# A change to a kernel

A Trainium2 kernel in Tile. Each change is traced through the code before it is run; then its result is given, and at the end why.

## The inputs

From the reference program:

~~~python
D_MODEL = 1024
BATCH = 1
SEQ = 1024
DEPTH = 1
CTX_LEN = 256
GRID_W = 64
D_CONV = 1024
CONV_W = 3
N_HEADS = 8
DK = 64
DV = 128
D_MLSTM = N_HEADS * DV
D_FF = 4 * D_MODEL
CHUNK = 128
N_DIR = 2
N_BRANCH = 2
EPS = 1e-6
STATE_SPLITS = (N_HEADS * DK, D_MLSTM, N_DIR * N_HEADS, N_DIR * N_HEADS)
REST_SPLITS = (N_HEADS * DK, D_MLSTM, D_CONV, D_CONV, D_CONV, N_BRANCH * D_MODEL)
COL_SPLITS = STATE_SPLITS + REST_SPLITS
D_IN = sum(COL_SPLITS)
N_STATE_COLS = sum(STATE_SPLITS)
COL_OFFSETS = tuple(np.cumsum(COL_SPLITS)[:-1].tolist())
STATE_OFFSETS = tuple(np.cumsum(STATE_SPLITS)[:-1].tolist())
F_GATE_OFFSET = N_HEADS * DK + D_MLSTM + N_DIR * N_HEADS
kernel_name = "hybrid_conv_mlstm_prefix_dit"
_drawn_inputs = setup_inputs
def setup_inputs(seed: int = 0) -> dict:
    key = jax.random.key(seed)
    ks = jax.random.split(key, 20)
    def nrm(k, shape, s):
        return jax.random.normal(k, shape, jnp.float32) * s
    b_in = nrm(ks[7], (DEPTH, D_IN), 0.02)
    b_in = b_in.at[:, F_GATE_OFFSET:F_GATE_OFFSET + N_DIR * N_HEADS].add(
        jnp.tile(jnp.linspace(3.0, 6.0, N_HEADS), N_DIR))
    return {
        "x": nrm(ks[0], (BATCH, SEQ, D_MODEL), 1.0),
        "c": nrm(ks[1], (BATCH, D_MODEL), 1.0),
        "ctx": nrm(ks[2], (BATCH, CTX_LEN, D_MODEL), 1.0),
        "c_ctx": nrm(ks[3], (D_MODEL,), 1.0),
        "w_mod": nrm(ks[4], (DEPTH, D_MODEL, 6 * D_MODEL), 0.5 * D_MODEL ** -0.5),
        "b_mod": nrm(ks[5], (DEPTH, 6 * D_MODEL), 0.02),
        "norm1_w": 1.0 + nrm(ks[6], (DEPTH, D_MODEL), 0.02),
        "w_in": nrm(ks[8], (DEPTH, D_MODEL, D_IN), D_MODEL ** -0.5),
        "b_in": b_in,
        "conv_w": nrm(ks[9], (DEPTH, CONV_W, D_CONV), 0.5),
        "mlstm_norm_w": 1.0 + nrm(ks[10], (DEPTH, D_MLSTM), 0.02),
        "w_conv_out": nrm(ks[11], (DEPTH, D_CONV, D_MODEL), D_CONV ** -0.5),
        "w_mlstm_out": nrm(ks[12], (DEPTH, D_MLSTM, D_MODEL), D_MLSTM ** -0.5),
        "w_out": nrm(ks[13], (DEPTH, D_MODEL, D_MODEL), D_MODEL ** -0.5),
        "norm2_w": 1.0 + nrm(ks[14], (DEPTH, D_MODEL), 0.02),
        "w_ff1": nrm(ks[15], (DEPTH, D_MODEL, D_FF), D_MODEL ** -0.5),
        "w_ff2": nrm(ks[16], (DEPTH, D_FF, D_MODEL), D_FF ** -0.5),
        "final_norm_w": 1.0 + nrm(ks[17], (D_MODEL,), 0.02),
    }
def setup_inputs(seed=0):
    import zlib
    import numpy as np
    out = dict(_drawn_inputs(seed))
    spreads = {}
    factors = {'ctx': 24.792,
     'c_ctx': 27.344,
     'norm1_w': 6.798,
     'mlstm_norm_w': 64.0,
     'norm2_w': 48.784,
     'final_norm_w': 8.045,
     'w_mlstm_out': 3.082}
    for name, (base, spread) in spreads.items():
        noise = np.random.default_rng([zlib.crc32(name.encode()), seed]).standard_normal(out[name].shape)
        drawn = base * np.exp(spread * noise) if base else spread * noise
        out[name] = __import__('jax').numpy.asarray(drawn.astype(out[name].dtype))
    for name, factor in factors.items():
        out[name] = (out[name] * factor).astype(out[name].dtype)
    return out
~~~

## The kernel

This version passes the check below. Parts that the changes do not touch are left out, as marked.

~~~python
from contextlib import ExitStack
import concourse.bass as bass
import concourse.tile as tile
from concourse import mybir
from concourse._compat import with_exitstack
F32 = mybir.dt.float32
F32R = mybir.dt.float32r
AF = mybir.ActivationFunctionType
ALU = mybir.AluOpType
PSUM = bass.MemoryType.PSUM
P = 128
D = 1024
KT = 8
T = 1024
TT = 8
NCTX = 2
H = 8
NF = 32
EPS = 1e-6
NPG = 36
NPG2 = 5
PAD_C, PAD_W, PAD_R = 96, 72, 54
PUMP = 1300.0
ORDER = (
    "m3 x2 x1 x3 h3 x0 h2 h0 n2 h1 m2 m0 r1 n3 m1 n0 r0 y1 k0 n1 m7 f0 y0 f1 m4 c0 c1 f2 m5 u0 m6 r2 r3 y2 m8 j0 c2 u1 m9 "
    "w0 f4 r4 f5 y3 w1 l0 u2 m11 y4 z0 m10 j1 m13 z1 f6 f3 c3 m12 g0 c4 u3 m14 u4 r5 v0 y5 g1 m15 j4 j3 c5 j2 r6 x4 g2 x6 "
    "y6 c6 u5 r7 j5 h4 b0 x7 u6 f7 y7 h7 j6 g3 x8 x5 c7 u7 v1 n7 v2 g4 g5 j7 g6 h6 g7 n4 h5 b1 h8 b2 n6 n5 x9 t1 e0 f15 f11 "
    "f12 h9 u12 n9 t2 u15 f10 u11 s2 f16 u10 f13 t0 s1 f14 s0 j11 t3 j10 n8 u13 u14 f20 f21 f17 j15 s3 j12 u16 u17 j17 u21 "
    "j16 g10 j14 u20 g11 g12 j13 f22 f24 t5 f27 f26 g13 j20 g14 u22 f23 u27 C0 s5 g15 f25 t4 g16 g17 s4 j22 t7 t6 e1 u23 "
# ... lines 30 to 35 stand in the diff
YC = 448
U_K, U_Q, U_O, U_X, U_GC, U_GB, U_MA, U_MB = 0, 4, 8, 16, 24, 32, 40, 48
NUNIT = 56
COLS = {}
_off = 0
for _name, _n in (("unit_b", NUNIT), ("n1", 8), ("n2", 8), ("mn", 8), ("cw", 24), ("bmod", 48), ("c2", 16)):
    COLS[_name] = (_off, _n)
    _off += _n
NCOL = _off
CST = {}
_off = 0
for _name, _n in (("ident", 128), ("mask", 256), ("ones", 128), ("ident2", 128), ("flip", 128), ("dsel", 128), ("t2", 64), ("tri", 256), ("e", 8), ("sel", 16), ("selt", 128), ("selc", 16), ("selct", 32), ("ec", 2), ("comb", 2)):
    if _name == "ident2":
        NCST0 = _off
    CST[_name] = (_off, _n)
    _off += _n
NCST = _off
@with_exitstack
# ... lines 54 to 81 stand in the diff
        return f"{s}_{uid[0]}"
    def page(shape, dt=F32, name="pg"):
        return pg.tile(shape, dt, tag="pg", name=nm(name))
    def half(name):
        return ws.tile([P, 512], F32, tag="half", name=nm(name), bufs=4)
    cols = cpool.tile([P, NCOL + PAD_C], F32, name="cols")[:, :NCOL]
    cst0 = cpool.tile([P, NCST0], F32, name="cst0")
    cst1 = page([P, NCST - NCST0], name="cst1")
    def col(name, i=0, n=1):
        o = COLS[name][0] + i
        return cols[:, o : o + n]
    def C(name):
        o, n = CST[name]
        if o < NCST0:
            return cst0[:, o : o + n]
        return cst1[:, o - NCST0 : o - NCST0 + n]
    ident, flip = C("ident"), C("flip")
    mask = C("mask").rearrange("p (d t) -> p d t", d=2)
    def split(src, hi, lo, eng_hi=None, eng_lo=None, pin=False):
        p, pinned[0] = pinned[0], pinned[0] or pin
        V.tensor_copy(hi, src) if eng_hi is V else A.activation(hi, src, AF.Copy)
        (eng_lo or G).tensor_tensor(lo, src, hi.bitcast(F32), op=ALU.subtract)
        pinned[0] = p
    def load_w_now(src, eng_lo=None, eng_hi=None):
        n = 1024
        st = ws.tile([P, n], F32, tag="wst", name=nm("wst"))
        dma(st, src, pin=False)
        hi = ws.tile([P, n], F32R, tag="whi", name=nm("whi"))
        lo = ws.tile([P, n], F32R, tag="wlo", name=nm("wlo"))
        split(st, hi, lo, eng_hi, eng_lo)
        return hi, lo
    stream, ready = [], []
    def fetch(n=1):
        while stream and len(ready) < n:
            ready.append(load_w_now(*stream.pop(0)))
    def take():
        fetch(1)
        w = ready.pop(0)
# ... lines 120 to 124 left out
    def pump_one():
        if beside:
            for f in beside.pop(0):
                keep(f)()
        while pumps:
# ... lines 130 to 132 left out
            except StopIteration:
                pumps.pop(0)
# ... lines 135 to 139 left out
    def keep(f):
        def call(*a, **kw):
            p, pinned[0] = pinned[0], True
            f(*a, **kw)
            pinned[0] = p
        return call
# ... lines 146 to 150 left out
    wm = ps_es.enter_context(tc.tile_pool(name="wm", bufs=2))
# ... lines 152 to 167 left out
    G.memset(sil32, 0.0)
# ... lines 169 to 173 left out
    def wide(st, eng_hi=None, eng_lo=None):
        hi, lo = page([P, 1024], F32R, "whi"), page([P, 1024], F32R, "wlo")
        split(st, hi, lo, eng_hi, eng_lo, pin=True)
        return hi, lo
    def load_wide(src, **kw):
        st = page([P, 1024], name="wst")
        dma(st, src)
        return wide(st, **kw)
    def load_wide_s(src, **kw):
        st = ws.tile([P, 1024], F32, tag="wst", name=nm("wst"))
        dma(st, src)
        return wide(st, **kw)
    def rstd_of(xt, scratch):
        ss = ws.tile([P, 1], F32, tag="ss", name=nm("ss"))
        keep(A.activation)(scratch, xt, AF.Square, accum_out=ss)
        sd = ws.tile([P, 1], F32, tag="sd", name=nm("sd"))
        A.activation(sd, ss, AF.Sqrt, bias=eps_c, scale=1.0 / D)
# ... lines 191 to 193 left out
    def transposed(tiles, k):
        b = bank(("m0", "o", "m1", "o")[k % 4])
        for j, t in enumerate(tiles):
            PE.transpose(b[:, j * P : (j + 1) * P], xs[t][:, k * P : (k + 1) * P], ident)
# ... lines 198 to 207 left out
    def mod_rows(k):
        b = bank("o")[:, 0:256]
        for n in (2 * k, 2 * k + 1):
            w = loads.pop(n)
            for j in range(4):
                PE.matmul(b[32 * j : 32 * j + 32, :], sil32[:, 4 * (n % 2) + j, :], w[:, j * 256 : j * 256 + 256], start=n % 2 == 0, stop=n % 2 == 1, skip_group_check=True)
        return b
    def mod_cols(k, r):
        for s_ in range(2):
            PE.matmul(mcol[:, 4 * k + 2 * s_ : 4 * k + 2 * s_ + 2], r[:, s_ * P : (s_ + 1) * P], comb, start=True, stop=True)
        V.tensor_tensor(mod1[:, :, :, k], mcol[:, 4 * k : 4 * k + 4].rearrange("p (s v) -> p v s", s=2), bmod1[:, :, k][:, None, :].to_broadcast([P, 2, 2]), op=ALU.add)
        V.tensor_scalar(mod1[:, :, 1, k], mod1[:, :, 1, k], 1.0, col("n1", k), op0=ALU.add, op1=ALU.mult)
    hh_ = [page([P, T], F32R, "hh") for _ in range(KT)]
    hl_ = [page([P, T], F32R, "hl") for _ in range(KT)]
    def modulate(src, hi, sh, sc, i, keep=None):
        tmp = keep if keep is not None else half("mtmp")[:, : src.free_size()]
        if i % 2 and keep is None:
            A.activation(tmp, src, AF.Identity, bias=sh, scale=sc)
        else:
            V.tensor_scalar(tmp, src, sc, sh, op0=ALU.mult, op1=ALU.add)
# ... lines 228 to 230 left out
    def modulate_split(src, hi, lo, sh, sc, i, keep=None):
        tmp = modulate(src, hi, sh, sc, i, keep)
        if hi is not None:
            (G if i % 2 else V).tensor_tensor(lo, tmp, hi.bitcast(F32), op=ALU.subtract)
# ... lines 235 to 237 left out
    def gemm_unit(w, act, rate=1.0):
        o = [bank(), bank()]
        for hf in range(2):
            for k in range(KT):
                for i, (a, b) in enumerate(PASS):
                    PE.matmul(o[hf], w[a][:, k * P : (k + 1) * P], act[b][k][:, hf * 512 : hf * 512 + 512], start=k == 0 and i == 0, stop=k == KT - 1 and i == 2)
                pump(650 * rate)
        return o
    hT = (hh_, hl_)
    def gemm_k(w, act, hf, o, k):
        for i, (a, b) in enumerate(PASS):
            for w_, o_ in zip(w, o):
                PE.matmul(o_, w_[a][:, k * P : (k + 1) * P], act[b][k][:, hf * 512 : hf * 512 + 512], start=k == 0 and i == 0, stop=k == KT - 1 and i == 2)
# ... lines 251 to 269 left out
    def blocks(name, bufs):
        return *[page([P, 7, 129], name=name) for _ in range(2)], wm.tile([P, 2, 129], F32, tag=name + "7", name=nm(name + "7"), bufs=bufs)
# ... lines 272 to 279 left out
    def v_out(p):
        vb = wm.tile([P, 256], F32, tag="vb", name=nm("vb"), bufs=1)
        if p:
            dma(vb, rows_d[0:1, p * 256 : p * 256 + 256].to_broadcast([P, 256]), pin=False)
        va = blocks("va", 2)
        vc = wm.tile([P, 2, 2, 129], F32, tag="vc", name=nm("vc"), bufs=1)
        for t_ in va:
            G.memset(t_[:, :, 128:129], 1.0)
        G.memset(vc[:, :, :, 128:129], 1.0)
# ... lines 289 to 297 left out
    def begin_v(p):
        wts = []
        fetch(2)
        for _ in range(2):
            hi, lo = [w.rearrange("p (k n) -> p k n", n=256) for w in ready.pop(0)]
# ... lines 303 to 305 left out
    def chunk_v(p, c, vs):
        _, _, _, wts, n = vs
        o = bank()
        for k in range(KT):
# ... lines 310 to 314 left out
            for i, (a, b) in enumerate(((0, 0), (0, 1), (1, 0))):
                PE.matmul(o[:, :n], acts[a], wts[k][b], start=k == 0 and i == 0, stop=k == KT - 1 and i == 2)
# ... lines 317 to 319 left out
    def chunk_out(p, c, vs, o):
        va, vc, vb, _, _ = vs
        for hs_, dst in both(va, c) if c < 8 else [(slice(0, 2), vc[:, :, c - 8])]:
            V.tensor_tensor(dst[:, :, 0:128], o[:, 0:256].rearrange("p (h v) -> p h v", h=2)[:, hs_], vb.rearrange("p (h v) -> p h v", h=2)[:, hs_], op=ALU.add)
# ... lines 324 to 335 left out
    def proj_k(p):
# ... lines 337 to 344 left out
        for k in range(KT):
            for i, (a, b) in enumerate(PASS):
                PE.matmul(o[:, :256], w[a][:, k * P : (k + 1) * P], (hch, hcl)[b][k // 4][:, cs_(k)], start=k == 0 and i == 0, stop=k == KT - 1 and i == 2)
# ... lines 348 to 350 left out
    def proj_q(p):
        q2 = [page([P, 2, 512], name="q2") for _ in range(2)]
# ... lines 353 to 365 left out
    def gates():
# ... lines 367 to 369 left out
        sm = [page([P, 1024], name="sm") for _ in range(3)]
# ... lines 371 to 376 left out
        u, v, r, rc, lf = [small(160) for _ in range(5)]
        A.activation(u, f, AF.Abs)
        A.activation(u, u, AF.Exp, scale=-1.0)
        V.tensor_scalar(v, u, 1.0, None, op0=ALU.add)
        V.tensor_scalar(r, v, -1.0, None, op0=ALU.add)
        V.tensor_tensor(r, u, r, op=ALU.subtract)
        V.reciprocal(rc, v)
        V.tensor_tensor(r, r, rc, op=ALU.mult)
        A.activation(v, v, AF.Ln)
        V.tensor_tensor(r, r, v, op=ALU.add)
        V.scalar_tensor_tensor(lf, f, 0.0, r, op0=ALU.min, op1=ALU.subtract)
        yield
        o = bank("u")
        for d in range(2):
            PE.matmul(o[:, d * 64 : d * 64 + 64], tri[:, d], lf[:, d * 64 : d * 64 + 64], start=True, stop=True)
            b0 = 128 + d * 16
            PE.matmul(o[:, b0 : b0 + 16], tri[:, d], lf[:, b0 : b0 + 16], start=True, stop=False)
            here, there = (8, 0) if d == 0 else (0, 8)
            PE.matmul(o[:, b0 + here : b0 + here + 8], ones, lf[:, b0 + there : b0 + there + 8], start=False, stop=True)
        o2 = bank("m0")
        PE.matmul(o2[:, 0:2], lf[:, 0:128], ones[:, 0:2], start=True, stop=True)
        PE.matmul(o2[0:32, 2:4], lf[:, 128:160], ones[:, 0:2], start=True, stop=True)
# ... lines 399 to 407 left out
        PE.matmul(o[:, 0:256], ga[:, 0:128], IF, start=True, stop=True)
        PE.matmul(o[0:32, 256:384], ga[:, 128:160], ident, start=True, stop=True)
# ... lines 410 to 424 left out
        PE.matmul(o[0:16, 0:16], C("sel"), eb, start=True, stop=True)
        PE.matmul(o[0:16, 16:19], C("selc")[0:32], ec[0:32], start=True, stop=True)
# ... lines 427 to 436 left out
        PE.matmul(o[:, 0:8], C("selt")[0:16], mp[0:16, 0:8], start=True, stop=True)
        PE.matmul(o[:, 8:40], ones[0:16], dg[0:16], start=True, stop=True)
        sel, mpr, ne, dec = small(8), small(1), small(1), small(1)
        V.tensor_tensor(sel, o[:, 0:8], E, op=ALU.mult)
        V.tensor_reduce(mpr, sel, axis=mybir.AxisListType.X, op=ALU.add)
# ... lines 442 to 444 left out
        V.tensor_scalar(dg2, ident, ne, None, op0=ALU.mult)
        A.activation(dec, mpr, AF.Exp, bias=ne)
# ... lines 447 to 451 left out
        PE.transpose(o[:, 128:256], q, ident)
        PE.matmul(o[:, 0:128], ones, dg2, start=True, stop=True)
# ... lines 454 to 463 left out
        PE.matmul(o[:, 0:128], ts, flip, start=True, stop=True)
        PE.matmul(o[:, 128:192], flip, ts[:, 64:128], start=True, stop=True)
        PE.matmul(o[:, 192:256], C("dsel"), td, start=True, stop=True)
        V.tensor_copy(nmr[64:128, 0], o[64:128, 0:128])
        A.activation(nmr[:, 1], nmr[:, 0], AF.Exp, bias=mpr)
        dma(nmd.rearrange("i r t -> r i t"), nmr, pin=False)
# ... lines 470 to 475 left out
    for t_ in wqz:
        G.memset(t_, 0.0)
    def mlstm(p, va, vc, kT, kcT, q2):
        h0 = 2 * p
        cs = blocks("cs", 1)
        def weighted_k(src, wk):
            kt_ = bank("u")
            PE.transpose(kt_[:, 0:128], src, ident)
            kw = wm.tile([P, 2, 2, 64], F32, tag="kw", name=nm("kw"))
            V.tensor_tensor(
                kw, kt_[:, 0:128].rearrange("p (h k) -> p h k", h=2)[:, :, None, :].to_broadcast([P, 2, 2, 64]),
                wk.rearrange("p d h -> p h d")[:, :, :, None].to_broadcast([P, 2, 2, 64]), op=ALU.mult)
            return kw.rearrange("p h d k -> p h (d k)")
        kwc = [weighted_k(kcT[:, c * P : (c + 1) * P], wkc[:, :, c, h0 : h0 + 2]) for c in range(2)]
        kw = weighted_k(kT[:, 0:P], gv["wk"][:, :, 0, h0 : h0 + 2])
        uo = bank("o")
        for hh in range(2):
            for c in range(2):
                PE.matmul(uo[:, hh * 129 : hh * 129 + 129], kwc[c][:, hh], vc[:, hh, c, :], start=c == 0, stop=c == 1)
        uv = uo[:, 0:258].rearrange("p (h v) -> p h v", h=2)
        for c, r_ in ((0, slice(0, 64)), (7, slice(64, 128))):
            for hs_, dst in both(cs, c):
                V.tensor_copy(dst[r_], uv[r_, hs_])
        yield
        us = blocks("us", 1)
        for c in range(8):
            kn = weighted_k(kT[:, (c + 1) * P : (c + 2) * P], gv["wk"][:, :, c + 1, h0 : h0 + 2]) if c < 7 else None
            uo = bank("o")
            for hh in range(2):
                PE.matmul(uo[:, hh * 129 : hh * 129 + 129], kw[:, hh], blk(va, c, hh), start=True, stop=True)
            for hs_, dst in both(us, c):
                A.copy(dst, uo[:, 0:258].rearrange("p (h v) -> p h v", h=2)[:, hs_])
            kw = kn
            yield
        def prep(c):
# ... lines 511 to 514 left out
            dma(e, nmv[0, :, c, h0 : h0 + 2, :].unsqueeze(0).to_broadcast([P, 2, 2, 128]), pin=False)
            w = wm.tile([P, 2, 128], F32, tag="w", name=nm("w"))
            for d in range(2):
                dma(w[d * 64 : d * 64 + 64], nmv[1, d : d + 1, c, h0 : h0 + 2, :].to_broadcast([64, 2, 128]), pin=False)
# ... lines 519 to 523 left out
            for d in range(2):
                ds_ = slice(d * 64, d * 64 + 64)
                G.tensor_tensor(wz[ds_, :, d, :], w[ds_], q2[c // 4][ds_, :, (c % 4) * P : (c % 4) * P + P], op=ALU.mult)
            return e, wz
        def scores(c, e):
            sd = []
            mt = bank(("m0", "m1")[c % 2])
            PE.matmul(mt[:, 0:256], kT[:, c * P : (c + 1) * P], qzz[0][:, c % 2].rearrange("p h t -> p (h t)"), start=True, stop=True)
            for hh in range(2):
                sdt = wm.tile([P, 2, 128], F32, tag="sdt", name=nm("sdt"), bufs=3)
                keep(V.tensor_tensor)(sdt, mt[:, None, hh * P : hh * P + P].to_broadcast([P, 2, 128]), e[:, :, hh], op=ALU.mult)
                sd.append(sdt)
# ... lines 536 to 546 left out
        hs = [page([P, 8, 128], name="hs") for _ in range(2)]
        ssq = wm.tile([P, 2, 8], F32, tag="ssq", name=nm("ssq"), bufs=2)
        for c in range(8):
# ... lines 550 to 552 left out
            for hh in range(2):
                ot = bank("o")
                for d in range(2):
                    os_ = ot[:, d * 129 : d * 129 + 129]
                    PE.matmul(os_, sd[hh][:, d], blk(va, c, hh), start=True, stop=False)
                    PE.matmul(os_, wz[:, hh, d, :], blk(cs, c, hh), start=False, stop=True)
                ots.append(ot)
            if c < 7:
                sd = scores(c + 1, pr[c + 1][0])
            if c < 6:
                pr.append(prep(c + 2))
# ... lines 564 to 576 left out
        A.activation(ssq, ssq, AF.Sqrt, bias=eps_c, scale=1.0 / 128)
        V.reciprocal(ssq, ssq)
        for hh in range(2):
            h = h0 + hh
            hT_ = hs[hh].rearrange("p c v -> p (c v)")
            for c0 in range(0, 8, 4):
                for c in range(c0, c0 + 4):
                    G.tensor_scalar(hs[hh][:, c, :], hs[hh][:, c, :], ssq[:, hh, c : c + 1], None, op0=ALU.mult) if c % 2 else A.activation(hs[hh][:, c, :], hs[hh][:, c, :], AF.Copy, scale=ssq[:, hh, c : c + 1])
                yield
                b = bank("u")
                for c in range(c0, c0 + 4):
                    PE.transpose(b[:, (c - c0) * P : (c - c0 + 1) * P], hs[hh][:, c, :], ident)
# ... lines 589 to 594 left out
    q20 = [page([P, 2, 512], name="q2") for _ in range(2)]
# ... lines 596 to 599 left out
    def feat(g, k):
        v, sl = (0, slice(g * 512, g * 512 + 512)) if g < 2 else (1, cs_(k))
        hi, lo = (hh_[k], hl_[k]) if g < 2 else (hch[k // 4], hcl[k // 4])
# ... lines 603 to 609 left out
        A.activation(xh, xs[t], AF.Square, accum_out=ss)
        sd = ws.tile([P, 1], F32, tag="sd", name=nm("sd"))
        A.activation(sd, ss, AF.Sqrt, bias=eps_c, scale=1.0 / D)
        made["h", t] = xh, sd
    def hat(t):
        xh, sd = made.pop(("h", t))
        rs = ws.tile([P, 1], F32, tag="rs", name=nm("rs"))
        V.reciprocal(rs, sd)
        V.tensor_scalar(xh, xs[t], rs, None, op0=ALU.mult)
        xs[t] = xh
    def item(i):
# ... lines 621 to 624 left out
        elif op in "bz":
            lows.pop((op, n), int)()
        elif op == "r":
            made[op, n] = mod_rows(n)
        elif op == "y":
            r = half("mrow")[:, 0:256]
            V.tensor_copy(r, made.pop(("r", n)))
            made[op, n] = r
        elif op == "c":
            mod_cols(n, made.pop(("y", n)))
# ... lines 635 to 640 left out
        elif op == "f":
            if n == 20:
                for h_ in (hch, hcl):
                    h_ += [page([P, 1024], F32R, "hc") for _ in range(2)]
            made[op, n] = transposed(TILES[g], k)
        elif op == "u":
            hi, _, sh, sc = feat(g, k)
            made[op, n] = modulate(made.pop(("f", n)), hi, sh, sc, k)
        elif op == "j":
            hi, lo, _, _ = feat(g, k)
            (G if k % 2 else V).tensor_tensor(lo, made.pop(("u", n)), hi.bitcast(F32), op=ALU.subtract)
        elif op == "w":
# ... lines 653 to 657 left out
            wkq.append((hi, lo))
# ... lines 659 to 665 left out
        elif op == "v":
            wv0.extend(load_v0(n))
        elif op == "t":
            made[op, n] = chunk_v(0, n, vs0)
        elif op == "s":
            chunk_out(0, n, vs0, made.pop(("t", n)))
# ... lines 672 to 679 left out
    pinned[0] = True
    for i in ORDER.split():
        item(i)
    pinned[0] = False
    pumps.append(gates())
    qzz.append(half("qzz").rearrange("p (i h t) -> p i h t", i=2, h=2))
    G.memset(qzz[0], 0.0)
    kT, kcT = proj_k(0)
    pumps.append(mlstm(0, *vs0[:2], kT, kcT, q20))
    for p in range(1, 4):
# ... lines 690 to 692 left out
        pumps.append(mlstm(p, va, vc, kT, kcT, q2))
    L, R = slice(0, 512), slice(512, 1024)
    homes = {}
    def home(n_, i, n, make, dt=F32, shape=(P, 1024)):
        if (n_, i % n) not in homes:
            homes[n_, i % n] = make(list(shape), dt, n_)
# ... lines 699 to 707 left out
        V.tensor_tensor(o, a, b, op=ALU.subtract)
    def add(o, a, b):
        V.tensor_tensor(o, a, b, op=ALU.add)
    def quads(name, n):
        return [dpool.tile([n, P, w], F32, name=f"{name}{i}") for i, w in enumerate((512, 1024, 1024, 1024))]
    class Pairs:
        FACTOR = {1: ("a", 0, "B11"), 2: ("a", 4, "B21"), 3: ("s34", 4, "B22"), 4: ("d", 0, "T4"), 5: ("s12", 0, "T1"), 6: ("s12", 4, "T2"), 7: ("s34", 0, "T3")}
        def __init__(self, pre, n, rows, ops, early, e11, u4, e22, e12, e21, post):
            self.pre, self.n, self.rows, self.ops, self.early = pre, n, rows, ops, early
            self.e11, self.u4, self.e22, self.e12, self.e21, self.post = e11, u4, e22, e12, e21, post
            self.raw, self.aw, self.us, self.xb, self.wb, self.vb = {}, {}, {}, {}, {}, {}
        def home(self, n_, *a, **kw):
            return home(self.pre + n_, *a, **kw)
        def load_row(self, p, i, own=False):
# ... lines 722 to 725 left out
            dma(st, self.rows(p)[i], pin=pinned[0])
            self.raw.setdefault(p, []).append(st)
# ... lines 728 to 730 left out
        def first_row(self, p):
            hi, lo = [self.home(t_, p, 2, lambda s_, d_, _: in_ws(s_, d_, t_), F32R) if p >= self.early else page([P, 1024], F32R, t_) for t_ in ("whi", "wlo")]
            split(self.raw[p][0], hi, lo, eng_lo=V)
            self.aw[p, "a"] = hi, lo
        def second_block(self, p):
            c = self.raw[p][1]
            t = self.home("a22", p, 2, page, F32R, (P, 2, 512)) if p else page([P, 2, 512], F32R, "a22")
            split(c[:, R], t[:, 0], t[:, 1], eng_lo=V)
            self.aw[p, "d"] = t[:, 0], t[:, 1]
        def sums(self, p):
            a, c = self.raw.pop(p)
# ... lines 742 to 746 left out
        def sums_row(self, p, i):
# ... lines 748 to 752 left out
            split(self.aw[p, "f"][i], hi, lo, eng_lo=V)
# ... lines 754 to 757 left out
        def product(self, p, m, o, more=False):
            n_, k0, b_ = self.FACTOR[m]
            w = self.aw[p, n_]
            for k in range(4):
                for i, (a, b) in enumerate(PASS):
                    keep(PE.matmul)(o, w[a][:, (k0 + k) * P : (k0 + k + 1) * P], self.ops[b_, k][b], start=not more and k == 0 and i == 0, stop=k == 3 and i == 2, skip_group_check=True)
# ... lines 764 to 768 left out
        def m2(self, p):
            self.product(p, 2, self.xb[p], more=True)
            self.e11(p, self.xb.pop(p))
# ... lines 772 to 777 left out
            self.product(p, 7, self.wb[p])
        def m5(self, p):
            z = fbank()
            self.product(p, 5, z)
            u4 = self.u4(p)
            add(u4, z, self.us[p])
            self.e22(p, self.wb[p], u4)
            if p in self.vb:
                self.e12(p, self.vb.pop(p))
        def m3(self, p):
            v = fbank()
            self.product(p, 3, v)
            if p in self.wb:
                self.e12(p, v)
            else:
                self.vb[p] = v
        def m4(self, p):
# ... lines 795 to 802 stand in the diff
                self.m1(p)
                if p == self.early:
                    self.end_d(p - 1)
                self.post(p - 1)
                self.m6(p)
                each(p)
                if n:
                    self.first_row(n)
                    self.second_block(n)
                    if n + 1 < self.n:
                        self.load_pair(n + 1)
                self.m2(p)
                if n:
                    self.sums(n)
                if n is None and last:
                    last()
                self.m7(p)
                each(p)
                self.m5(p)
                if n:
                    self.sums_row(n, 0)
                self.m3(p)
                each(p)
                if n:
                    self.sums_row(n, 1)
                self.m4(p)
# ... lines 829 to 839 left out
    def o_unit(h):
# ... lines 841 to 851 left out
        else:
            right_rows(bq, h - 4, first_rows.pop(h - 4), r, *[page([P, T], name="bsum") for _ in range(2)])
    hops = {}
    for k in range(4):
        hops["B11", k] = hh_[k][:, L], hl_[k][:, L]
        hops["B21", k] = hh_[4 + k][:, L], hl_[4 + k][:, L]
        hops["B22", k] = hh_[4 + k][:, R], hl_[4 + k][:, R]
        hops["T1", k] = hh_[k][:, R], hl_[k][:, R]
    GATES = [(U_MB, 0), (U_O, 2), (U_MB, 1), (U_O, 3), (U_MB, 2), (U_MB, 3)] + [(U_MA, j) for j in range(4)]
    HPAIRS = GATES + [(u, j) for j in range(4) for u in (U_X, U_GC, U_GB)]
    ROWS = "Hx Ha Ha Ha Ha Hx Ha Hx Ha Hx".split()
    sgd = {u: dpool.tile([KT, P, D], F32, name=f"sg{u}") for u in (U_MB, U_MA)}
    hrow, hu4 = {}, {}
    def hb(p, i):
        u, j = HPAIRS[p]
        return col("unit_b", u + j + 4 * i)
    def rows_of(p, i):
        u = HPAIRS[p][0]
        n_ = ROWS[p] if p < len(GATES) else "Hx" if u in (U_X, U_GC) else "Ha"
        return home(n_, i, 2, page)
    def times(dst, o, b):
        V.scalar_tensor_tensor(dst, o, b, dst, op0=ALU.add, op1=ALU.mult)
    def h11(p, o):
        u, c = HPAIRS[p][0], rows_of(p, 0)
# ... lines 876 to 881 left out
    def hu4_(p):
        hu4[p] = half("u4") if HPAIRS[p][0] in (U_GC, U_GB) else rows_of(p, 0)[:, R]
        return hu4[p]
    def h22(p, w, u4):
        u, d = HPAIRS[p][0], rows_of(p, 1)
# ... lines 887 to 894 left out
    def h12(p, v):
        u, j = HPAIRS[p]
        c, u4 = rows_of(p, 0), hu4.pop(p)
# ... lines 898 to 907 left out
    def h21(p, w, u2):
        u, j = HPAIRS[p]
# ... lines 910 to 920 left out
    def hpost(p):
        u, j = HPAIRS[p]
# ... lines 923 to 929 left out
                V.scalar_tensor_tensor(av[:, :, 0:63], xv[:, :, 1:64], col("cw", 16 + n), av[:, :, 0:63], op0=ALU.mult, op1=ALU.add)
        elif u == U_O:
            c, d, f12, f34 = [home(n_, i, 2, page) for n_ in ("Ha", "Hx") for i in range(2)]
            for r, t_ in ((c, f12), (d, f34)):
                V.tensor_tensor(r, r, t_, op=ALU.mult)
            right_rows(bq, j, c, d, f12, f34)
        elif u == U_GB:
            right_rows(aq, j, home("Ha", 0, 2, page), home("Ha", 1, 2, page), home("Hx", 0, 2, page), home("Hx", 1, 2, page))
    HE = 1
    hp = Pairs("H", len(HPAIRS), lambda p: [w_unit[HPAIRS[p][0] + HPAIRS[p][1] + 4 * i] for i in range(2)], hops, HE, h11, hu4_, h22, h12, h21, hpost)
    ft = {}
    def f_(i, k):
        return ft[i][k // 2][:, k % 2, :]
    def join(i, k0, s):
        def first(k):
            if k == 0:
# ... lines 946 to 952 stand in the diff
            if (i, k) not in hops:
                hi, lo = page([P, 2, 512], F32R, "oh"), page([P, 2, 512], F32R, "ol")
                for j in range(2):
                    hops[i, k + j] = hi[:, j, :], lo[:, j, :]
            split(f_(f, k), *hops[i, k], eng_lo=V)
    joins = join("B22", 4, R) + join("B12", 0, R) + join("B11", 0, L)
    beside += [[] for _ in range(BESIDE)]
    for n_ in range(len(joins) + 2):
        beside.append([f for f in (joins[n_][0] if n_ < len(joins) else None, joins[n_ - 2][1] if n_ >= 2 else None) if f])
    beside += [[] for _ in range(8)]
    at = BESIDE + 11
    for k in range(4):
# ... lines 965 to 970 stand in the diff
                hp.load_row(0, i, own=True)
            hp.first_row(0)
            hp.second_block(0)
            hp.sums(0)
        o_unit(h)
    while beside:
# ... lines 977 to 982 stand in the diff
    pg2 = ctx.enter_context(tc.tile_pool(name="pg2", bufs=NPG2))
    def page2(shape, dt=F32, name="pg2"):
        return pg2.tile(shape, dt, tag="pg2", name=nm(name))
    m2 = cpool.tile([P, 4, 8], F32, name="m2")
    ones_c = cpool.tile([P, 2], F32, name="ones_c")
    V.memset(ones_c, 1.0)
    def mod_rest():
        acc = page2([P, D], name="macc")
        st = in_mst([P, D], F32, "mst")
        for s in range(4):
            for k in range(KT):
                dma(st, w_mod[k * P : (k + 1) * P, s * D : (s + 1) * D])
                yield
                if k == 0:
                    V.tensor_scalar(acc, st, sil[:, k, 0:1], None, op0=ALU.mult)
                else:
                    V.scalar_tensor_tensor(acc, st, sil[:, k, 0:1], acc, op0=ALU.mult, op1=ALU.add)
            yield
            b = fbank()
            for k in range(KT):
                PE.matmul(b[:, 2 * k : 2 * k + 2], acc[:, k * P : (k + 1) * P], ones_c, start=True, stop=True)
            V.tensor_tensor(m2[:, s], b[:, 0 : 2 * KT : 2], col("bmod", 16 + 8 * s, 8), op=ALU.add)
            if s == 2:
                V.scalar_tensor_tensor(m2[:, 2], m2[:, 2], 1.0, col("n2", 0, 8), op0=ALU.add, op1=ALU.mult)
    def grow(s, bs):
        g = page([P, D], name="grow")
        for hf in range(2):
            for k in range(4):
# ... lines 1011 to 1022 stand in the diff
        fturn[0] += 1
        return fb[(fturn[0] - 1) % 8]
    hp.load_pair(1)
    hp.m1(0)
    hp.m3(0)
    h_operand("T2", "B22")
    hp.m2(0)
    hp.m7(0)
    h_operand("T1", "B12")
    hp.m6(0)
    for k in range(4):
        sub(f_("B21", k), f_("B21", k), f_("B22", k))
    hp.m5(0)
    h_operand("T4", "B21")
    hp.first_row(1)
    hp.second_block(1)
    hp.sums(1)
    hp.sums_row(1, 0)
    hp.load_pair(2)
    hp.m4(0)
    hp.sums_row(1, 1)
    pumps.append(mod_rest())
    def each(p):
        if p > HE and HPAIRS[p][0] not in (U_GB, U_O):
            pump_one()
        if HPAIRS[p][0] == U_O and p not in hrow:
            hrow[p] = [home("Hx", i, 2, page) for i in range(2)]
            for i in range(2):
                dma(hrow[p][i], hsd[HPAIRS[p][1] + 4 * i])
        if p == len(HPAIRS) - 2:
# ... lines 1053 to 1059 left out
    def ring(n_, i, dt, n=4):
        return home("2" + n_, i, n, lambda s_, d_, _: (in_ws if i % n < 2 else page)(s_, d_, n_), dt)
    def gw(k, i):
        return home(f"Gw{i}", k, 4, page)
    def g_gather(i):
        g, m, k = gsteps[i]
        w, q, _ = gemms[g]
# ... lines 1067 to 1074 left out
        l_ = {1: a[:, L], 6: st[:, L], 2: b[:, L], 7: a[:, L], 5: a[:, R], 4: b[:, R], 3: b[:, L]}[m]
        if m == 6:
            sub(a[:, L], a[:, L], a[:, R])
            sub(st[:, L], b[:, R], a[:, L])
        elif m == 7:
            sub(b[:, L], b[:, L], b[:, R])
            add(b[:, L], b[:, L], a[:, L])
        elif m == 5:
            add(a[:, R], a[:, R], b[:, R])
        gst[i] = l_, st[:, R]
    def g_prepare(i):
        hi, lo = ring("whi", i, F32R), ring("wlo", i, F32R)
        for src, s in zip(gst.pop(i), (L, R)):
            split(src, hi[:, s], lo[:, s], eng_lo=V)
        gmade[i] = hi, lo
    def g_first():
        for i in range(AHEAD):
# ... lines 1092 to 1098 stand in the diff
    gate = {}
    t2 = [None] * KT
    Mp = {}
    def gated(g, n, s, first):
        t = gate[g, n][:, s]
        st_ = [first] if first else []
        if g:
            st_.append(lambda: add(t2[n][:, s], t2[n][:, s], t))
        return st_
    def joined(hf, n):
        if (hf, n // 2) not in Mp:
            Mp[hf, n // 2] = page([P, 2, 512], F32R, "Mh"), page([P, 2, 512], F32R, "Ml")
        hi, lo = Mp[hf, n // 2]
        split(t2[n][:, hf * 512 : hf * 512 + 512], hi[:, n % 2], lo[:, n % 2], eng_lo=V)
    def mul(o, a, b):
        V.tensor_tensor(o, a, b, op=ALU.mult)
    def block(n_, j, pool=page):
# ... lines 1116 to 1119 left out
    for i, (g, m, k) in enumerate(gsteps):
# ... lines 1121 to 1125 left out
        ab = gmade.pop(i)
        for j in range(4):
            for n_, (a, b) in enumerate(PASS):
                keep(PE.matmul)(X[j], ab[a][:, j * P : (j + 1) * P], ab[b][:, R], start=m not in (2, 4) and k == 0 and n_ == 0, stop=k == 3 and n_ == 2, skip_group_check=True)
# ... lines 1130 to 1135 left out
        for _ in range(-(-len(later) // (4 - k))):
            later.pop(0)()
        if i == 16:
            hpost(len(HPAIRS) - 1)
# ... lines 1140 to 1145 left out
        for j in range(4):
            if m == 1:
                A.copy(U2[j], X[j])
            elif m == 6:
                later.append(lambda j=j, X=X: add(U2[j], X[j], U2[j]))
            elif m == 2:
                later += gated(g, j, L, lambda j=j, X=X, g=g: mul(gate[g, j][:, L], X[j], gate[g, j][:, L]))
            elif m == 7:
                later.append(lambda j=j, X=X: add(V22[j], X[j], U2[j]))
            elif m == 5:
                U4 = [half("u4") for _ in range(4)] if j == 0 else U4
                later.append(lambda j=j, X=X, U4=U4: add(U4[j], X[j], U2[j]))
                later.append(lambda j=j, X=X: add(V22[j], X[j], V22[j]))
            elif m == 4:
                later.append(lambda j=j, X=X: add(U2[j], X[j], U2[j]))
            elif m == 3:
                later.append(lambda j=j, X=X, U4=U4: add(U4[j], X[j], U4[j]))
        if m == 2 and g:
            later += [lambda n=n: joined(0, n) for n in range(4)]
        if m == 5:
            for j in range(4):
                later += gated(g, 4 + j, R, lambda j=j, g=g: mul(gate[g, 4 + j][:, R], V22[j], gate[g, 4 + j][:, R]))
        elif m == 4:
            for j in range(4):
                later += gated(g, 4 + j, L, lambda j=j, g=g: mul(gate[g, 4 + j][:, L], U2[j], gate[g, 4 + j][:, L]))
            if g:
                later += [lambda n=n: joined(0, n) for n in range(4, KT)]
        elif m == 3:
            for j in range(4):
                later += gated(g, j, R, lambda j=j, g=g, U4=U4: mul(gate[g, j][:, R], U4[j], gate[g, j][:, R]))
    later += [lambda n=n: joined(1, n) for n in range(KT)]
    leave("G")
# ... lines 1178 to 1184 stand in the diff
    f0 = [page([P, 2, 512], name="f0") for _ in range(4)]
    f1 = []
    ops = {}
    def feat2(fs, k):
        return fs[k // 2][:, k % 2, :]
    def part(i, k):
        return ops[i, k]
    def operand(i, src, later=False, **kw):
        todo = []
        for k in range(0, 4, 2):
            hi, lo = page([P, 2, 512], F32R, "oh"), page([P, 2, 512], F32R, "ol")
            for j in range(2):
                ops[i, k + j] = hi[:, j, :], lo[:, j, :]
                todo.append(lambda k=k, j=j: split(src(k + j), *part(i, k + j), eng_lo=V, **({n: e[j] for n, e in kw.items()})))
                if not later:
                    todo.pop(0)()
        return todo
    def out_proj(tg, hf, besides=()):
        s_ = slice(hf * 512, hf * 512 + 512)
        bs = [fbank() for _ in range(4)]
        for q in range(4):
            w = take()
            for kk in range(2):
                k = 2 * q + kk
                for j, b in enumerate(bs):
                    t = 4 * tg + j
                    for i, (a_, w_) in enumerate(PASS):
                        PE.matmul(b, Mp[tg, k // 2][a_][:, k % 2, j * P : (j + 1) * P], w[w_][:, kk * 512 : kk * 512 + 512], start=k == 0 and i == 0, stop=k == KT - 1 and i == 2)
            if besides:
                besides[q]()
        for j, b in enumerate(bs):
# ... lines 1216 to 1218 left out
            (G if j % 2 else V).tensor_tensor(x1[t][:, s_], x1[t][:, s_], tmp, op=ALU.add)
    def norm2(tg):
        hats = []
        for t in range(4 * tg, 4 * tg + 4):
# ... lines 1223 to 1225 left out
            hats.append(xh)
            store(x1s[t], x1[t])
        return hats
    def h2_feature(hats, fs, k, b, e=None):
        for j, xh in enumerate(hats):
            PE.transpose(b[:, j * P : (j + 1) * P], xh[:, k * P : (k + 1) * P], ident)
# ... lines 1232 to 1243 left out
    fe = 3
    def f11(p, o):
        fc[p] = home("Ffc", p, 2, page) if p >= fe else page([P, 1024], name="fc")
        A.activation(fc[p][:, L], o, AF.Relu)
    def f22(p, w, u4):
        fd[p] = home("Ffd", 0, 1, page) if p >= fe - 1 else page([P, 1024], name="fd")
# ... lines 1250 to 1262 left out
    def fpost(p):
        c, d = fc.pop(p), fd.pop(p)
# ... lines 1265 to 1271 left out
    fp = Pairs("F", NP, lambda p: [w_f1[p], w_f1[p + NP]], ops, fe, f11, lambda p: fc[p][:, R], f22, f12, f21, fpost)
    def some(n):
        for _ in range(n):
            if later:
                later.pop(0)()
    load_x1(0)
    out_proj(0, 0, (lambda: some(12), lambda: some(4), lambda: g1.append(grow(0, fb[4:6])), lambda: some(4)))
    load_x1(1)
    out_proj(0, 1)
    for i in range(2):
        fp.load_row(0, i, own=True)
    hats = norm2(0)
    out_proj(1, 0, (lambda: fp.first_row(0), lambda: fp.load_row(1, 0, own=True), lambda: fp.second_block(0), lambda: (fp.sums(0), fp.second_row(0))))
    for k in range(KT):
        h2_feature(hats, f0, k, fbank())
    fp.load_row(1, 1, own=True)
    fp.load_row(2, 0, own=True)
    out_proj(1, 1, (
        lambda: (fp.first_row(1), fp.second_block(1)),
        lambda: operand("B11", lambda k: feat2(f0, k), eng_hi=(A, V)),
# ... lines 1292 to 1302 stand in the diff
    for k in range(4):
        for j in (k, 4 + k):
            h2_feature(hats, f1, j, fb[fe + (2 * k + j // 4) % (8 - fe)], A)
        sub(t1(k), b12(k), t1(k))
        sub(t2_(k), b22(k), t1(k))
        if k:
            parts_.pop(0)()
    parts_.pop(0)()
    for i in range(2):
        fp.load_row(2, i)
    fp.sums_row(1, 0)
    for k in range(4):
        sub(b12(k), b22(k), b12(k))
    fp.m2(0)
    fp.m2(1)
    operand("T3", b12)
    fp.m2(2)
# ... lines 1320 to 1335 left out
    fp.sums_row(2, 1)
    fp.load_pair(3)
    fp.m3(1)
    fp.m4(0)
    fp.end_d(0)
    fp.m4(1)
    fp.end_d(1)
    fp.m6(2)
    fp.post(0)
    fp.m7(2)
    fp.m5(2)
    fp.first_row(3)
    fp.second_block(3)
    fp.sums(3)
    fp.sums_row(3, 0)
    fp.m3(2)
    fp.post(1)
# ... lines 1353 to 1358 stand in the diff
    def quarter(q, k, dst=None):
        if dst is None:
            if k % 2 == 0:
                wq[q, k // 2] = page([P, 2, 512], name="wq")
            dst = wq[q, k // 2][:, k % 2, :]
        r = (k + NP * (q // 2)) * P
        dma(dst, w_f2[r : r + P, (q % 2) * 512 : (q % 2) * 512 + 512])
    def wblock(q, k):
        return wq[q, k // 2][:, k % 2, :]
    steps = [(m, k) for m in (1, 5, 2, 6, 7, 3, 4) for k in range(NP)]
    sums2, made2 = {}, {}
    def gather(i):
        m, k = steps[i]
        st = ring("wst", i, F32, 6)
        t_, h_ = SRC[m]
        dma(st[:, L], fq[t_][k][:, h_ * 512 : h_ * 512 + 512])
        b = st[:, R]
# ... lines 1376 to 1397 left out
    def prepare(i):
        m, k = steps[i]
        st, b = sums2.pop(i)
        hi, lo = ring("whi", i, F32R), ring("wlo", i, F32R)
        if m in (2, 7, 4):
            split(st, hi, lo, eng_lo=V)
        else:
            split(st[:, L], hi[:, L], lo[:, L], eng_lo=V)
            split(b, hi[:, R], lo[:, R], eng_lo=V)
        made2[i] = hi, lo
    def step(i, ts, o, more):
        m, k = steps[i]
        ab = made2[i]
        for j in ts:
            for n_, (a, b) in enumerate(PASS):
                keep(PE.matmul)(o[j], ab[a][:, j * P : (j + 1) * P], ab[b][:, R], start=not more and k == 0 and n_ == 0, stop=k == NP - 1 and n_ == 2, skip_group_check=True)
    CUT = 288
    last_banks = Y[2][:, :CUT], Y[3][:, : 512 - CUT]
    def last_tile(i, c):
# ... lines 1417 to 1419 left out
        for n_, (a, b) in enumerate(PASS):
            keep(PE.matmul)(last_banks[c], ab[a][:, 3 * P : 4 * P], ab[b][:, cols_], start=k == 0 and n_ == 0, stop=k == NP - 1 and n_ == 2, skip_group_check=True)
    AHEAD = 3
    def four(name):
        t = [page2([P, 2, 512], name=name) for _ in range(2)]
        return [t[j // 2][:, j % 2, :] for j in range(4)]
    def gated_sum(t, s, o, u=None):
        tmp = []
        def first():
            tmp.append(half("ftmp"))
            V.tensor_tensor(tmp[0], o, u if u is not None else g2[:, s], op=ALU.add if u is not None else ALU.mult)
        steps_ = [first]
        if u is not None:
            steps_.append(lambda: V.tensor_tensor(tmp[0], tmp[0], g2[:, s], op=ALU.mult))
        steps_.append(lambda: V.tensor_tensor(x1[t][:, s], x1[t][:, s], tmp[0], op=ALU.add))
        return steps_
    def load_rows(ts):
        for t in ts:
            x1[t] = page([P, D], name="x1")
            dma(x1[t], x1s[t])
    def finish(t):
        y = page([P, D], name="y")
        rs = rstd_of(x1[t], y)
        V.scalar_tensor_tensor(y, x1[t], rs, fw, op0=ALU.mult, op1=ALU.mult)
        store(out[t * P : (t + 1) * P, :], y)
    def first_steps():
        for i in range(AHEAD):
# ... lines 1447 to 1453 stand in the diff
    assert not later
    for i in range(tail):
        m, k = steps[i]
        if i + AHEAD + 1 < len(steps):
            gather(i + AHEAD + 1)
        prepare(i + AHEAD)
        o = Y if m in (5, 6, 3) else X
        if m == 4:
            step(i, range(3), o, True)
            for c in range(2):
                last_tile(i, c)
        else:
            step(i, range(4), o, m == 2)
        if i == 1:
            fp.post(NP - 1)
            ua, ub = four("ua"), four("ub")
# ... lines 1470 to 1477 left out
        for _ in range(2 if m == 3 else 1):
            if later:
                later.pop(0)()
        if k == NP - 1:
            assert not later
# ... lines 1483 to 1498 left out
            elif m == 3:
                a, b, c, d = [gated_sum(j, R, Y[j], ub[j]) for j in (2, 3, 0, 1)]
                a.pop(0)()
                b.pop(0)()
# ... lines 1503 to 1506 left out
    for j in range(4):
# ... lines 1508 to 1514 left out
        G.tensor_tensor(xf[:, R], x1[t][:, R], fw[:, R], op=ALU.mult)
# ... lines 1516 to 1539 left out
        dma(out[t * P : (t + 1) * P, :], y, pin=False)
# ... lines 1541 to 1601 left out
def kernel(**inputs):
# ... lines 1603 to 1609 left out
    for name, a in _layout({k: _np.asarray(v) for k, v in inputs.items()}).items():
        arrays[f"in_{name}_dram"] = a
        args.append(nc.dram_tensor(f"in_{name}_dram", a.shape, _mybir.dt.from_np(a.dtype), kind="ExternalInput").ap())
    args.append(nc.dram_tensor("out_0_dram", (T, D), F32, kind="ExternalOutput").ap())
# ... lines 1614 to 1617 left out
~~~

## The check

Each version is built for the chip and then run in the instruction-level simulator with its race detector on. The run must end, and the outputs must be finite and agree with the reference within bounds. A version can fail by a data race, a semaphore race, a deadlock, NaN or inf, wrong values, a read of memory that it has not written, or a refusal by the build. The simulator fills memory that was never written with NaN and refuses most reads of bytes that still belong to an earlier tile. Tile gives a tile its slot at its first write; tiles of one tag take their slots in the order in which the code first writes them, while other ready work may be reordered; a deadlock over slots is found when the kernel is built.

## Change 1, to the kernel above

~~~diff
--- before.py
+++ after.py
@@ -30,6 +30,9 @@
     "j27 u24 j21 u25 j23 s7 j25 s6 j24 u26 j26 t9 t8 s8 s9 "
 )
 MOD_RATE = 0.16
+EARLY = None
+HEADS = None
+PAIRS = None
 PLAIN_O = (0, 4, 1, 5)
 BESIDE = 6
 O_RATE = 1.2
@@ -54,28 +57,52 @@
 def tile_block(ctx: ExitStack, tc: tile.TileContext, x, cx, w_mod1, w_mod, w_v0, w_v, w_unit, w_conv, w_mls, w_o, w_f1, w_f2, cols_d, rows_d, cst_d, out):
     nc = tc.nc
     pinned = [False]
+    held = []
+    class Held(dict):
+        def __init__(self):
+            self.n, self.last = {}, None
+        def put(self, letter, f):
+            if letter != "P" or self.last != "P":
+                self.n[letter] = self.n.get(letter, -1) + 1
+            self.last = letter
+            self.setdefault(f"{letter}{self.n[letter]}", []).append(f)
+    def hold():
+        held.append(Held())
+        pinned[0] = True
+    def issue(order):
+        kept = held.pop()
+        order = order.split() if order else list(kept)
+        assert sorted(order) == sorted(kept), set(order) ^ set(kept)
+        for t in order:
+            for f in kept[t]:
+                f()
     class Engine:
-        def __init__(self, e):
-            self.e = e
+        def __init__(self, e, letter):
+            self.e, self.letter = e, letter
         def __getattr__(self, name):
             f = getattr(self.e, name)
             def call(*a, **kw):
+                if held:
+                    held[-1].put(self.letter, lambda: call(*a, **kw))
+                    return
                 i = f(*a, **kw)
                 if pinned[0]:
                     tc.keep_in_program_order(i)
-                return i
             return call
-    V, A, G, PE, SY = Engine(nc.vector), Engine(nc.scalar), Engine(nc.gpsimd), Engine(nc.tensor), nc.sync
+    V, A, G, PE, SY = Engine(nc.vector, "V"), Engine(nc.scalar, "A"), Engine(nc.gpsimd, "G"), Engine(nc.tensor, "P"), Engine(nc.sync, "S")
     cpool = ctx.enter_context(tc.tile_pool(name="cpool", bufs=1))
     dpool = ctx.enter_context(tc.tile_pool(name="dpool", bufs=1, space=bass.MemoryType.DRAM))
     pg = ctx.enter_context(tc.tile_pool(name="pg", bufs=NPG))
     ws = ctx.enter_context(tc.tile_pool(name="ws", bufs=2))
     def store(dst, src):
-        nc.gpsimd.dma_start(dst, src)
+        if held:
+            G.dma_start(dst, src)
+        else:
+            nc.gpsimd.dma_start(dst, src)
     def dma(dst, src, pin=True):
-        i = SY.dma_start(dst, src)
-        if pin:
-            tc.keep_in_program_order(i)
+        p, pinned[0] = pinned[0], pin
+        SY.dma_start(dst, src)
+        pinned[0] = p
     uid = [0]
     def nm(s):
         uid[0] += 1
@@ -795,8 +822,8 @@
             self.product(p, 4, self.wb[p], more=True)
         def end_d(self, p):
             self.e21(p, self.wb.pop(p), self.us.pop(p))
-        def steady(self, p0, last=None, each=lambda p: None):
-            for p in range(p0, self.n):
+        def steady(self, p0, last=None, each=lambda p: None, end=None):
+            for p in range(p0, end or self.n):
                 n = p + 1 if p + 1 < self.n else None
                 if p > self.early:
                     self.end_d(p - 1)
@@ -946,7 +973,7 @@
                 ft[i] = [page([P, 2, 512], name="ft") for _ in range(2)]
             dma(f_(i, k), hh_[k0 + k][:, s].bitcast(F32))
         def second(k):
-            tc.keep_in_program_order(nc.gpsimd.dma_start(f_(i, k), hl_[k0 + k][:, s].bitcast(F32), accum_op=ALU.add))
+            G.dma_start(f_(i, k), hl_[k0 + k][:, s].bitcast(F32), accum_op=ALU.add)
         return [(lambda k=k: first(k), lambda k=k: second(k)) for k in range(4)]
     def h_operand(i, f, ks=range(4)):
         for k in ks:
@@ -965,6 +992,7 @@
         beside[at + k].append(lambda k=k: sub(f_("B22", k), f_("B22", k), f_("B12", k)))
         beside[at + 2 + k].append(lambda k=k: h_operand("T3", "B22", (k,)))
         beside[at + 4 + k].append(lambda k=k: (sub(f_("B12", k), f_("B12", k), f_("B11", k)), add(f_("B22", k), f_("B22", k), f_("B11", k))))
+    hold()
     for h in PLAIN_O:
         if h == PLAIN_O[-1]:
             for i in range(2):
@@ -977,6 +1005,8 @@
         pump_one()
     drain()
     assert not beside
+    issue(HEADS)
+    pinned[0] = False
     qzz.clear()
     ps_es.close()
     psg2.append(ctx.enter_context(tc.tile_pool(name="psg2", bufs=5, space=PSUM)))
@@ -1011,12 +1041,12 @@
                 PE.transpose(bs[hf][:, k * P : (k + 1) * P], m2[:, s, 4 * hf + k : 4 * hf + k + 1].to_broadcast([P, P]), ident)
             A.copy(g[:, hf * 512 : hf * 512 + 512], bs[hf])
         return g
+    hold()
     hp.second_row(0)
     steps_ = join("B21", 4, L)
     for i in range(2):
         for f in steps_:
             f[i]()
-    pinned[0] = True
     fb = [bank() for _ in range(8)]
     fturn = [0]
     def fbank():
@@ -1092,7 +1122,11 @@
             g_gather(i)
             g_prepare(i)
         g_gather(AHEAD)
-    hp.steady(HE, g_first, each)
+    hp.steady(HE, each=each, end=4)
+    issue(PAIRS)
+    hp.steady(4, each=each, end=len(HPAIRS) - 2)
+    hold()
+    hp.steady(len(HPAIRS) - 2, g_first, each)
     hp.end_d(len(HPAIRS) - 1)
     c_ = fturn[0] % 8
     sets = [fb[(c_ + i) % 8] for i in range(4)], [fb[(c_ + 4 + i) % 8] for i in range(4)]
@@ -1178,7 +1212,6 @@
     leave("2")
     fturn[0] = 0
     fb = sets[0] + sets[1]
-    pinned[0] = False
     g1 = []
     x1 = [None] * TT
     x1s = dpool.tile([TT, P, D], F32, name="x1s")
@@ -1292,11 +1325,10 @@
         lambda: (fp.first_row(2), fp.raw.pop(2), fp.sums(1)),
         lambda: operand("B21", lambda k: feat2(f0, 4 + k), eng_hi=(A, V)),
     ))
-    pinned[0] = True
     hats = norm2(1)
     for p in range(fe):
         fp.m1(p)
-    f1 += [page([P, 2, 512], name="f1") for _ in range(4)]
+    f1.extend(page([P, 2, 512], name="f1") for _ in range(4))
     t2f = [page([P, 2, 512], name="t2f") for _ in range(2)]
     b12, b22, t1, t4, t2_ = (lambda k: feat2(f1, k)), (lambda k: feat2(f1, 4 + k)), (lambda k: feat2(f0, k)), (lambda k: feat2(f0, 4 + k)), (lambda k: feat2(t2f, k))
     parts_ = operand("T2", t2_, later=True)
@@ -1353,6 +1385,8 @@
     fp.load_pair(4)
     fp.sums_row(3, 1)
     fp.m4(2)
+    fp.steady(fe, end=fe + 2)
+    issue(EARLY)
     X, Y = fb[0:4], fb[4:8]
     SRC = {1: (0, 0), 2: (1, 0), 4: (1, 1), 5: (2, 0), 6: (2, 1), 7: (3, 0), 3: (3, 1)}
     wq = {}
@@ -1447,7 +1481,7 @@
             gather(i)
             prepare(i)
         gather(AHEAD)
-    fp.steady(fe, first_steps)
+    fp.steady(fe + 2, first_steps)
     fp.end_d(NP - 1)
     LAST = 4
     tail = len(steps) - LAST
~~~

### Trace

1. Hunks in order.
   - Constants `EARLY`, `HEADS`, `PAIRS`, all `None`.
   - `Held`, `hold`, `issue`; `Engine` gains a letter and a recording path and loses `return i`. `SY` becomes an `Engine`. `store` and `dma` go through the wrappers.
   - `steady` gets `end`.
   - `second` in `join` calls `G.dma_start`.
   - `hold()` before `PLAIN_O`; `issue(HEADS)` and `pinned[0] = False` after the drain.
   - `hold()` before `hp.second_row(0)`, replacing `pinned[0] = True`.
   - `hp.steady` in three pieces, with `issue(PAIRS)` and a new `hold()`.
   - One `pinned[0] = False` and one `pinned[0] = True` removed; `f1.extend`.
   - `fp.steady` in two pieces, with `issue(EARLY)`.
   No tile shape, tag, bank or index changes.

2. Does replay keep the order? `put` raises the counter unless `letter` and `self.last` are both "P". For V, P, P, A, P the keys are V0, P0 (two calls), A0, P1. A P key grows only while no other letter intervenes. With `None`, `order` is `list(kept)`, which is insertion order, and the assert compares equal lists. Replay is therefore the written sequence.

3. Do the lambdas bind late? `lambda: call(*a, **kw)` closes over one invocation's own `a` and `kw`. Access patterns such as `hi.bitcast(F32)` are formed when the call is recorded. Reusing `st` or `o` in a loop does not alter a recorded call. `issue` pops `held` first, so `if held` is false on replay and nothing is re-recorded.

4. Can an unrecorded instruction overtake a recorded one? The direct `nc.gpsimd.dma_start` of `join` now goes through `G`, and `store` uses `G` when held. `dma` goes through `SY`. Every printed compute call in the held ranges uses V, A, G or PE, `keep(PE.matmul)` included, since it fetches the same wrapper. `V.memset(ones_c, 1.0)` precedes the second `hold()` and is issued directly, after `issue(HEADS)`. Its reader in `mod_rest` comes later. This closes.

5. Does anything use the dropped return value? The printed lines that took an instruction's result were `tc.keep_in_program_order(nc.gpsimd...)` and the old `dma`; both called a raw engine, not the wrapper, and both are rewritten. No other printed line takes a result from an engine call.

6. Does a pool close before its recorded users are issued? `issue(HEADS)` stands before `qzz.clear()` and `ps_es.close()`, so the wm and first PSUM tiles are traced inside their pools. `psg2` and `pg2` open after it and before the next `hold()`. The tile() calls made while recording reserve nothing, because slots go at first writes, and those replay in written order.

7. Pair loops. `HPAIRS` has 10 + 12 = 22 entries, `HE` = 1. The pieces are p = 1..3, 4..19, 20..21.
   - `n = p + 1 if p + 1 < self.n` still uses 22, so p = 3 prepares row 4 and p = 19 prepares row 20.
   - At p = 4, `end_d(3)` runs first, as it did unsplit. At p = 21, `n` is None and `g_first` is passed there.
   - `end or self.n` gives 22 in the last piece.
   - For `fp`, p = 3, 4, then 5 onwards. p = 3 equals `early`, so `end_d(2)` follows `m1(3)`; p = 5 starts with `end_d(4)`. `first_steps` is defined before the second piece.
   No pair is skipped or repeated.

8. A generator across boundaries: `mod_rest` may record part of its work, then run directly after `issue(PAIRS)`, then record again. Each batch is issued before direct work resumes, so `acc` and `st` see the written order.

9. What does pinning do? A recorded call loses its record-time `pinned[0]`. On replay the flag is the one `hold()` set, True, because `split`, `keep` and `dma` restore what they found. So `pin=False` loads and previously free pump work are now kept in order. Correction to step 2: values and dependencies are unchanged, but the schedule is tighter, and the question is a slot cycle.

10. First candidate, `kw` in `mlstm`, with two slots from `wm`. `kwc` writes two tiles and `kw` a third before the matmuls on `kwc`. The third `V.tensor_tensor` waits for `PE.matmul(uo..., kwc[c][:, hh], ...)`. On PE those follow the third `PE.transpose`, which needs only a "u" bank released by earlier V reads. The matmuls need `kwc` and `vc`, both older. PE advances and V resumes, so there is no cycle. In the chunk loop `kn` is the second live tile, which fits.

11. `sdt` has three slots. Chunk c's matmuls read both `sd` tiles before `scores(c + 1)` writes two more, so V waits only on PE work already written. `pr.append(prep(c + 2))` follows chunk c's use of `wz`, leaving two live. `cs` and `us` have one slot each, and one mlstm's reads are written before the next one's copies if pumps are served in turn; some pump lines are left out.

12. `vc` has one slot, and `v_out(3)` writes it before the first `hold()`. If mlstm(2)'s reads of `vc` were recorded, a pinned PE stream of `o_unit` matmuls ahead of them could wait on a bank held by an unfinished `chunk_v(3)`. How far the pumps have run by then, and lines 690 to 692, are left out. The printed lines do not establish that cycle.

13. Weight streaming: `load_w_now` writes `st`, then both halves are split at once, so the "wst" slot frees without later work. `whi` and `wlo` have two slots each. `fetch(1)` in `take` loads only when nothing is ready, and `begin_v` asks for two and pops both. The end of `take` is left out; a prefetch of one beside the weight in use would still fit two slots.

14. Newly pinned stretch from `leave("2")` to `norm2(1)`. `later` holds 4 adds, 8 gated steps and 8 `joined`, 20 in all, matching `some(12)`, `some(4)`, `some(4)`. Could `load_x1(0)` block SY, then the weight load, then A, whose `joined` split frees `t2`? Clearly live are 8 Mh/Ml pages for hf 0, 8 `t2` and 4 gates: 20 of 36. The first twelve closures free the gates before `joined(1, n)` asks for more pages. No cycle is seen, though `block`'s homes are left out.

15. Stores in `norm2` now sit in order on GpSimd. The Trainium skill says a DMA depending on another must wait on its completion semaphore. Tile derives those waits from the accesses to `x1s`, which are unchanged, so the later reload by `load_rows` is still ordered. Pinning adds order and removes none, so no new race follows.

16. Weighing: reordering, lost results, pools and split loops all close. The remaining risk is a slot deadlock from pinning the heads and out_proj stretches. The riskiest new access is the pinned third `kw` write, closed by the `kwc` matmuls that PE reaches without V. The forecast is a pass, with deadlock as the alternative.

Verdict before the run: it passes the check (chance of passing: 64 in 100).

### Result

The version passed the check.

## Why change 1 passed

A near version read memory that it had not written, or went out of bounds:

~~~text
RuntimeError: Attempt to read data for sbuf tensor ft_786_4109 (id: 550) accessed memory that's potentially conflicting with
  - q2_562_3005 (line 111, id: 408)
~~~

From that version to this one:

~~~diff
--- before.py
+++ after.py
@@ -974,5 +974,5 @@
             dma(f_(i, k), hh_[k0 + k][:, s].bitcast(F32))
         def second(k):
-            tc.keep_in_program_order(nc.gpsimd.dma_start(f_(i, k), hl_[k0 + k][:, s].bitcast(F32), accum_op=ALU.add))
+            G.dma_start(f_(i, k), hl_[k0 + k][:, s].bitcast(F32), accum_op=ALU.add)
         return [(lambda k=k: first(k), lambda k=k: second(k)) for k in range(4)]
     def h_operand(i, f, ks=range(4)):
~~~

Recording must catch every instruction of a held stretch. The leak that the near version shows was the accumulate step of `join`, which the old code sent as `tc.keep_in_program_order(nc.gpsimd.dma_start(f_(i, k), ..., accum_op=ALU.add))`, past the wrapper. Its partner, `dma(f_(i, k), hh_...)`, goes through `SY`, which after the change is an `Engine` and so is put into `held[-1]`.

The near version differs only in that line. There `first(k)` was merely recorded while the accumulating DMA was issued at once, ahead of the write that it adds to. The accumulate reads its destination. A tile gets its slot at its first write, so the `ft` tile took its slot through the accumulate, before its own plain write. The message shows the read of `ft_786_4109` meeting bytes that still count as `q2_562_3005`, another page of tag "pg".

With `G.dma_start(f_(i, k), ..., accum_op=ALU.add)` the accumulate is recorded after its `first`, and `issue` replays the list in insertion order: plain write, then add. The deciding rule comes from the code (what is recorded and replayed), with the message confirming it. Tile derives the wait between the two DMAs from that order.

On a chip. No chip run of this version is shown, and a pass in the simulator leaves that open.

The trace in hindsight. Step 4 decided it: it names the direct `nc.gpsimd.dma_start` of `join` and closes it by `G`, exactly where the near version broke. Step 16 nevertheless ranks "the pinned third `kw` write" as the riskiest access; the near run points to the accumulate. Step 9 says "now kept in order" of `pin=False` loads, and that stands: `dma` loosens `pinned[0]` only while recording, and the replay runs with the True that `hold()` set. Step 11 says that `cs` and `us` "have one slot each"; that holds only of their `wm` tiles of tags `cs7` and `us7`, since `blocks` takes the other two tiles of each from `page`. Steps 12, 13 and 14 rested on left-out lines; the pass settles their doubts about a build-time slot deadlock for this program.

To carry over. When a change defers instructions by recording them in a wrapper, check that every instruction issued in the recorded stretch goes through that wrapper, above all one that reads a tile whose first write is recorded.
